# Ordering of the adaLN gate-row sums that run beside the SSD projection phase

A Trainium2 kernel in raw Bass, reviewed for correctness before it was run.

## The reference

~~~python
import math
import jax, jax.numpy as jnp
from jax import lax
import numpy as np
D_MODEL = 2048
BATCH = 1
SEQ = 256
DEPTH = 1
GRID_W = 64
CTX_LEN = 256
EPS = 1e-6
F32 = jnp.float32
SSD_D_INNER = 2048
SSD_HEADDIM = 64
SSD_HEADS = SSD_D_INNER // SSD_HEADDIM
SSD_GROUPS = 4
SSD_STATE = 128
SSD_CHUNK = 128
SSD_CONV = 5
SSD_GN = SSD_GROUPS * SSD_STATE
SSD_XBC = SSD_D_INNER + 2 * SSD_GN
HY_WIDTH = 2048
HY_ORDER = 2
HY_SHORT = 3
HY_EMB = 33
HY_BANDS = (HY_EMB - 1) // 2
HY_FILTER_HIDDEN = 64
HY_DECAY_TARGET = 1e-2
HY_FAST_DECAY_PCT = 0.3
HY_SLOW_DECAY_PCT = 1.5
N_BRANCH = 2
COL_Z = 0
COL_XBC = COL_Z + SSD_D_INNER
COL_DT = COL_XBC + SSD_XBC
COL_HY = COL_DT + 2 * SSD_HEADS
COL_GATE = COL_HY + (HY_ORDER + 1) * HY_WIDTH
IN_COLS = COL_GATE + N_BRANCH * D_MODEL
MOE_GROUPS = 4
MOE_PER_GROUP = 4
MOE_EXPERTS = MOE_GROUPS * MOE_PER_GROUP
MOE_HIDDEN = 512
MOE_TOPK = 2
kernel_name = 'hybrid_ssd_hyena_hmoe_dit_block'
def rmsnorm(x, g):
    xf = x.astype(F32)
    y = xf * lax.rsqrt(jnp.mean(xf * xf, axis=-1, keepdims=True) + EPS)
    return (y * g.astype(F32)).astype(x.dtype)
def modulate(h, shift, scale):
    return h * (1 + scale) + shift
def adaln(cvec, w, b, n):
    m = jax.nn.silu(cvec) @ w[:, :n * D_MODEL] + b[:n * D_MODEL]
    return jnp.split(m[..., None, :], n, axis=-1)
def flip(t):
    return jnp.flip(t, axis=1)
def short_conv(u, w, b, rows):
    bsz, L, C = u.shape
    K = w.shape[0]
    v = u if rows is None else u.reshape(bsz * rows, GRID_W, C)
    out = lax.conv_general_dilated(v, w[:, None, :].astype(u.dtype), window_strides=(1,),
                                   padding=[(K // 2, K // 2)],
                                   dimension_numbers=('NWC', 'WIO', 'NWC'),
                                   feature_group_count=C)
    return out.reshape(bsz, L, C) + b.astype(u.dtype)
def dt_pair(dt_raw, dt_bias):
    bsz, L, _ = dt_raw.shape
    return jax.nn.softplus(dt_raw.astype(F32).reshape(bsz, L, 2, SSD_HEADS) + dt_bias.astype(F32))
def ssd_chunked(xs, dt, a, bm, cm, h0):
    bsz, L, H, P = xs.shape
    G, N, Q = SSD_GROUPS, SSD_STATE, SSD_CHUNK
    R = H // G
    nc = L // Q
    xd = (xs.astype(F32) * dt[..., None]).reshape(bsz, nc, Q, G, R, P)
    ad = (dt * a).reshape(bsz, nc, Q, G, R).transpose(0, 3, 4, 1, 2)
    bc = bm.astype(F32).reshape(bsz, nc, Q, G, N)
    cc = cm.astype(F32).reshape(bsz, nc, Q, G, N)
    acs = jnp.cumsum(ad, axis=-1)
    lower = jnp.tril(jnp.ones((Q, Q), dtype=bool))
    decay_in = jnp.exp(jnp.where(lower, acs[..., :, None] - acs[..., None, :], -jnp.inf))
    cb = jnp.einsum('bclgn,bcsgn->bgcls', cc, bc)
    y_diag = jnp.einsum('bgcls,bgrcls,bcsgrp->bclgrp', cb, decay_in, xd)
    decay_to_end = jnp.exp(acs[..., -1:] - acs)
    chunk_states = jnp.einsum('bcsgn,bgrcs,bcsgrp->cbgrpn', bc, decay_to_end, xd)
    chunk_decay = jnp.exp(acs[..., -1]).transpose(3, 0, 1, 2)
    def step(h, inp):
        s, d = inp
        return d[..., None, None] * h + s, h
    h_final, h_in = lax.scan(step, h0.astype(F32), (chunk_states, chunk_decay))
    y_off = jnp.einsum('bclgn,cbgrpn,bgrcl->bclgrp', cc, h_in, jnp.exp(acs))
    return (y_diag + y_off).reshape(bsz, L, H, P), h_final
def ssd_final_state(xs, dt, a, bm):
    bsz, L, H, P = xs.shape
    G = SSD_GROUPS
    R = H // G
    acs = jnp.cumsum(dt * a, axis=1)
    w = (jnp.exp(acs[:, -1:] - acs) * dt).reshape(bsz, L, G, R)
    return jnp.einsum('blgn,blgr,blgrp->bgrpn', bm.astype(F32), w,
                      xs.astype(F32).reshape(bsz, L, G, R, P))
def gated_rmsnorm(y, z, g):
    bsz, L, _ = y.shape
    yz = (y * jax.nn.silu(z.astype(F32))).reshape(bsz, L, SSD_GROUPS, -1)
    yz = yz * lax.rsqrt(jnp.mean(yz * yz, axis=-1, keepdims=True) + EPS)
    return yz.reshape(bsz, L, SSD_D_INNER) * g.astype(F32)
def hyena_filters(L, lp):
    t = jnp.linspace(0.0, 1.0, L, dtype=F32)
    w = 2 * math.pi * jnp.arange(L, dtype=F32)[:, None] / L
    bands = jnp.linspace(1e-4, HY_BANDS - 1, HY_BANDS, dtype=F32)[None, :]
    feats = jnp.concatenate([t[:, None], jnp.cos(bands * w), -jnp.sin(bands * w)], axis=-1)
    h = jnp.sin(lp['hy_f_freq1'].astype(F32) * (feats @ lp['hy_f_w1'].astype(F32) + lp['hy_f_b1'].astype(F32)))
    h = jnp.sin(lp['hy_f_freq2'].astype(F32) * (h @ lp['hy_f_w2'].astype(F32) + lp['hy_f_b2'].astype(F32)))
    h = (h @ lp['hy_f_w3'].astype(F32)).reshape(L, HY_ORDER, 2, HY_WIDTH)
    max_decay = math.log(HY_DECAY_TARGET) / HY_FAST_DECAY_PCT
    min_decay = math.log(HY_DECAY_TARGET) / HY_SLOW_DECAY_PCT
    deltas = jnp.abs(jnp.linspace(min_decay, max_decay, HY_WIDTH, dtype=F32))
    h = h * jnp.exp(-t[:, None] * deltas[None, :])[:, None, None, :]
    k = jnp.concatenate([h[:, :, 0], jnp.zeros((1, HY_ORDER, HY_WIDTH), F32),
                         jnp.flip(h[1:, :, 1], axis=0)], axis=0)
    k = k / jnp.sum(jnp.abs(k), axis=0, keepdims=True)
    return jnp.fft.rfft(k, n=2 * L, axis=0)
def fft_long_conv(u, kf, bias):
    L = u.shape[1]
    uf = jnp.fft.rfft(u, n=2 * L, axis=1)
    y = jnp.fft.irfft(uf * kf[None], n=2 * L, axis=1)[:, :L]
    return y + u * bias.astype(F32)
def mixer(p, rows, h0f, h0b, lp):
    bsz, L, _ = p.shape
    dtype = p.dtype
    z = p[..., COL_Z:COL_XBC]
    xbc = jax.nn.silu(short_conv(p[..., COL_XBC:COL_DT], lp['ssd_conv_w'], lp['ssd_conv_b'], rows))
    xs = xbc[..., :SSD_D_INNER].reshape(bsz, L, SSD_HEADS, SSD_HEADDIM)
    bm = xbc[..., SSD_D_INNER:SSD_D_INNER + SSD_GN].reshape(bsz, L, SSD_GROUPS, SSD_STATE)
    cm = xbc[..., SSD_D_INNER + SSD_GN:].reshape(bsz, L, SSD_GROUPS, SSD_STATE)
    dt = dt_pair(p[..., COL_DT:COL_HY], lp['ssd_dt_bias'])
    a = -jnp.exp(lp['ssd_a_log'].astype(F32))
    yf, hf = ssd_chunked(xs, dt[:, :, 0], a[0], bm, cm, h0f)
    yb, hb = ssd_chunked(flip(xs), flip(dt[:, :, 1]), a[1], flip(bm), flip(cm), h0b)
    y = yf + flip(yb) + lp['ssd_d'].astype(F32)[:, None] * xs.astype(F32)
    y_ssd = gated_rmsnorm(y.reshape(bsz, L, SSD_D_INNER), z, lp['ssd_norm_g']).astype(dtype)
    kf = hyena_filters(L, lp)
    u3 = short_conv(p[..., COL_HY:COL_GATE], lp['hy_conv_w'], lp['hy_conv_b'], rows).astype(F32)
    v, x1, x2 = jnp.split(u3, 3, axis=-1)
    z2 = x1 * fft_long_conv(v, kf[:, 0], lp['hy_bias'][0])
    y_hy = (x2 * fft_long_conv(z2, kf[:, 1], lp['hy_bias'][1])).astype(dtype)
    gates = jax.nn.sigmoid((p[..., COL_GATE:] + lp['gate_b']).astype(F32)).astype(dtype)
    merged = gates[..., :D_MODEL] * (y_ssd @ lp['w_ssd_out']) + gates[..., D_MODEL:] * (y_hy @ lp['w_hy_out'])
    return merged @ lp['w_o'], hf, hb
def context_states(hc, w_in, conv_w, conv_b, dt_bias, a_log):
    xb_cols = SSD_D_INNER + SSD_GN
    xb = jax.nn.silu(short_conv(hc @ w_in[:, COL_XBC:COL_XBC + xb_cols], conv_w[:, :xb_cols],
                                conv_b[:xb_cols], None))
    bsz, L, _ = xb.shape
    xs = xb[..., :SSD_D_INNER].reshape(bsz, L, SSD_HEADS, SSD_HEADDIM)
    bm = xb[..., SSD_D_INNER:].reshape(bsz, L, SSD_GROUPS, SSD_STATE)
    dt = dt_pair(hc @ w_in[:, COL_DT:COL_HY], dt_bias)
    a = -jnp.exp(a_log.astype(F32))
    h_fwd = ssd_final_state(xs, dt[:, :, 0], a[0], bm)
    h_bwd = ssd_final_state(flip(xs), flip(dt[:, :, 1]), a[1], flip(bm))
    return h_fwd, h_bwd
def hier_moe(h, w_rg, b_rg, w_re, b_re, w_gate, w_up, w_down):
    g_logits = (h @ w_rg).astype(F32) + b_rg.astype(F32)
    g_prob = jax.nn.softmax(g_logits, axis=-1)
    _, g_idx = lax.top_k(g_logits, 1)
    g_w = jnp.take_along_axis(g_prob, g_idx, axis=-1)
    bsz, L, _ = h.shape
    e_logits = ((h @ w_re).astype(F32) + b_re.astype(F32)).reshape(bsz, L, MOE_GROUPS, MOE_PER_GROUP)
    e_in_group = jnp.einsum('blge,blg->ble', e_logits, jax.nn.one_hot(g_idx[..., 0], MOE_GROUPS, dtype=F32))
    e_val, e_idx = lax.top_k(e_in_group, MOE_TOPK)
    e_w = jax.nn.softmax(e_val, axis=-1) * g_w
    expert = g_idx * MOE_PER_GROUP + e_idx
    combine = jnp.sum(jax.nn.one_hot(expert, MOE_EXPERTS, dtype=F32) * e_w[..., None], axis=-2)
    hid = jax.nn.silu(jnp.einsum('bld,edf->blef', h, w_gate)) * jnp.einsum('bld,edf->blef', h, w_up)
    hid = hid * combine.astype(h.dtype)[..., None]
    return jnp.einsum('blef,efd->bld', hid, w_down)
def setup_inputs(seed: int = 0) -> dict:
    key = jax.random.key(seed)
    keys = list(jax.random.split(key, 40))
    def nrm(shape, scale):
        return scale * jax.random.normal(keys.pop(), shape, F32)
    def uni(shape, lo, hi):
        return jax.random.uniform(keys.pop(), shape, F32, lo, hi)
    def dt_bias_init(shape):
        dt0 = jnp.exp(uni(shape, math.log(1e-3), math.log(1e-1)))
        return dt0 + jnp.log(-jnp.expm1(-dt0))
    D = D_MODEL
    return {
        'x': nrm((BATCH, SEQ, D), 1.0),
        'c': nrm((BATCH, D), 1.0),
        'ctx': nrm((BATCH, CTX_LEN, D), 1.0),
        'c_ctx': nrm((D,), 1.0),
        'ada_w': nrm((DEPTH, D, 6 * D), 0.5 * D ** -0.5),
        'ada_b': nrm((DEPTH, 6 * D), 0.02),
        'norm1_g': 1.0 + nrm((DEPTH, D), 0.02),
        'w_in': nrm((DEPTH, D, IN_COLS), D ** -0.5),
        'ssd_conv_w': nrm((DEPTH, SSD_CONV, SSD_XBC), SSD_CONV ** -0.5),
        'ssd_conv_b': nrm((DEPTH, SSD_XBC), 0.02),
        'ssd_dt_bias': dt_bias_init((DEPTH, 2, SSD_HEADS)),
        'ssd_a_log': jnp.log(uni((DEPTH, 2, SSD_HEADS), 1.0, 16.0)),
        'ssd_d': 1.0 + nrm((DEPTH, SSD_HEADS), 0.1),
        'ssd_norm_g': 1.0 + nrm((DEPTH, SSD_D_INNER), 0.02),
        'w_ssd_out': nrm((DEPTH, SSD_D_INNER, D), SSD_D_INNER ** -0.5),
        'hy_conv_w': nrm((DEPTH, HY_SHORT, (HY_ORDER + 1) * HY_WIDTH), HY_SHORT ** -0.5),
        'hy_conv_b': nrm((DEPTH, (HY_ORDER + 1) * HY_WIDTH), 0.02),
        'hy_f_w1': nrm((DEPTH, HY_EMB, HY_FILTER_HIDDEN), HY_EMB ** -0.5),
        'hy_f_b1': nrm((DEPTH, HY_FILTER_HIDDEN), 0.1),
        'hy_f_freq1': 1.0 + nrm((DEPTH, HY_FILTER_HIDDEN), 0.05),
        'hy_f_w2': nrm((DEPTH, HY_FILTER_HIDDEN, HY_FILTER_HIDDEN), HY_FILTER_HIDDEN ** -0.5),
        'hy_f_b2': nrm((DEPTH, HY_FILTER_HIDDEN), 0.1),
        'hy_f_freq2': 1.0 + nrm((DEPTH, HY_FILTER_HIDDEN), 0.05),
        'hy_f_w3': nrm((DEPTH, HY_FILTER_HIDDEN, HY_ORDER * 2 * HY_WIDTH), HY_FILTER_HIDDEN ** -0.5),
        'hy_bias': nrm((DEPTH, HY_ORDER, HY_WIDTH), 0.5),
        'w_hy_out': nrm((DEPTH, HY_WIDTH, D), HY_WIDTH ** -0.5),
        'gate_b': nrm((DEPTH, N_BRANCH * D), 0.02),
        'w_o': nrm((DEPTH, D, D), D ** -0.5),
        'norm2_g': 1.0 + nrm((DEPTH, D), 0.02),
        'moe_w_rg': nrm((DEPTH, D, MOE_GROUPS), D ** -0.5),
        'moe_b_rg': nrm((DEPTH, MOE_GROUPS), 0.01),
        'moe_w_re': nrm((DEPTH, D, MOE_EXPERTS), D ** -0.5),
        'moe_b_re': nrm((DEPTH, MOE_EXPERTS), 0.01),
        'moe_w_gate': nrm((DEPTH, MOE_EXPERTS, D, MOE_HIDDEN), D ** -0.5),
        'moe_w_up': nrm((DEPTH, MOE_EXPERTS, D, MOE_HIDDEN), D ** -0.5),
        'moe_w_down': nrm((DEPTH, MOE_EXPERTS, MOE_HIDDEN, D), MOE_HIDDEN ** -0.5),
        'final_g': 1.0 + nrm((D,), 0.02),
    }
def reference(x, c, ctx, c_ctx, ada_w, ada_b, norm1_g, w_in, ssd_conv_w, ssd_conv_b, ssd_dt_bias,
              ssd_a_log, ssd_d, ssd_norm_g, w_ssd_out, hy_conv_w, hy_conv_b, hy_f_w1, hy_f_b1,
              hy_f_freq1, hy_f_w2, hy_f_b2, hy_f_freq2, hy_f_w3, hy_bias, w_hy_out, gate_b, w_o,
              norm2_g, moe_w_rg, moe_b_rg, moe_w_re, moe_b_re, moe_w_gate, moe_w_up, moe_w_down,
              final_g):
    rows = x.shape[1] // GRID_W
    for i in range(DEPTH):
        last = i == DEPTH - 1
        lp = dict(ssd_conv_w=ssd_conv_w[i], ssd_conv_b=ssd_conv_b[i], ssd_dt_bias=ssd_dt_bias[i],
                  ssd_a_log=ssd_a_log[i], ssd_d=ssd_d[i], ssd_norm_g=ssd_norm_g[i],
                  w_ssd_out=w_ssd_out[i], hy_conv_w=hy_conv_w[i], hy_conv_b=hy_conv_b[i],
                  hy_f_w1=hy_f_w1[i], hy_f_b1=hy_f_b1[i], hy_f_freq1=hy_f_freq1[i],
                  hy_f_w2=hy_f_w2[i], hy_f_b2=hy_f_b2[i], hy_f_freq2=hy_f_freq2[i],
                  hy_f_w3=hy_f_w3[i], hy_bias=hy_bias[i], w_hy_out=w_hy_out[i],
                  gate_b=gate_b[i], w_o=w_o[i])
        moe_args = (moe_w_rg[i], moe_b_rg[i], moe_w_re[i], moe_b_re[i], moe_w_gate[i], moe_w_up[i],
                    moe_w_down[i])
        sh1, sc1, gt1, sh2, sc2, gt2 = adaln(c, ada_w[i], ada_b[i], 6)
        hx = modulate(rmsnorm(x, norm1_g[i]), sh1, sc1)
        if last:
            csh1, csc1 = adaln(c_ctx, ada_w[i], ada_b[i], 2)
            hc = modulate(rmsnorm(ctx, norm1_g[i]), csh1, csc1)
            h0f, h0b = context_states(hc, w_in[i], ssd_conv_w[i], ssd_conv_b[i], ssd_dt_bias[i], ssd_a_log[i])
        else:
            csh1, csc1, cgt1, csh2, csc2, cgt2 = adaln(c_ctx, ada_w[i], ada_b[i], 6)
            hc = modulate(rmsnorm(ctx, norm1_g[i]), csh1, csc1)
            zero_state = jnp.zeros((ctx.shape[0], SSD_GROUPS, SSD_HEADS // SSD_GROUPS, SSD_HEADDIM, SSD_STATE), F32)
            out_c, h0f, h0b = mixer(hc @ w_in[i], None, zero_state, zero_state, lp)
            ctx = ctx + cgt1 * out_c
            ctx = ctx + cgt2 * hier_moe(modulate(rmsnorm(ctx, norm2_g[i]), csh2, csc2), *moe_args)
        out_x, _, _ = mixer(hx @ w_in[i], rows, h0f, h0b, lp)
        x = x + gt1 * out_x
        x = x + gt2 * hier_moe(modulate(rmsnorm(x, norm2_g[i]), sh2, sc2), *moe_args)
    return rmsnorm(x, final_g)
_drawn_inputs = setup_inputs
def setup_inputs(seed=0):
    import zlib
    import numpy as np
    out = dict(_drawn_inputs(seed))
    spreads = {}
    factors = {'ctx': 14.984,
     'c_ctx': 17.811,
     'ada_b': 2.94,
     'norm1_g': 8.0,
     'ssd_conv_b': 64.0,
     'ssd_d': 52.88,
     'ssd_norm_g': 64.0,
     'hy_conv_b': 8.0,
     'hy_f_w1': 2.942,
     'hy_f_b1': 8.0,
     'hy_f_freq1': 8.0,
     'hy_f_b2': 6.619,
     'hy_f_freq2': 8.0,
     'gate_b': 8.0,
     'norm2_g': 6.897,
     'moe_b_rg': 41.731,
     'moe_b_re': 59.369,
     'final_g': 8.649,
     'ssd_a_log': 4.056}
    for name, (base, spread) in spreads.items():
        noise = np.random.default_rng([zlib.crc32(name.encode()), seed]).standard_normal(out[name].shape)
        drawn = base * np.exp(spread * noise) if base else spread * noise
        out[name] = __import__('jax').numpy.asarray(drawn.astype(out[name].dtype))
    for name, factor in factors.items():
        out[name] = (out[name] * factor).astype(out[name].dtype)
    return out
~~~

## The kernel before

This version deadlocked:

~~~text
DeadlockException: Deadlock detected!
simulate(): machine quiescent with 5 timeline(s) still parked — deadlock:
  core 0 I-1429: parked on SemWait { wait: SyncWait { sync_type: semaphore, id: 154, ant_name: Some("p2_grow"), wait_mode: sem_ge_imm, wait_value: Some(4), wait_reg: None }, receive_overhead_ns: 8 }
  core 0 I-2588: parked on SemWait { wait: SyncWait { sync_type: semaphore, id: 140, ant_name: Some("p2_tok_copied"), wait_mode: sem_ge_imm, wait_value: Some(26), wait_reg: None }, receive_overhead_ns: 12 }
  core 0 I-2859: parked on SemWait { wait: SyncWait { sync_type: semaphore, id: 153, ant_name: Some("p2_gsum"), wait_mode: sem_ge_imm, wait_value: Some(4), wait_reg: None }, receive_overhead_ns: 4 }
  core 0 I-3456: parked on SemWait { wait: SyncWait { sync_type: semaphore, id: 97, ant_name: Some("barrier_Pool_Activation_PE_DVE_SP_release"), wait_mode: sem_ge_imm, wait_value: Some(1), wait_reg: None }, receive_overhead_ns: 11 }
  core 0 I-3458: parked on SemWait { wait: SyncWait { sync_type: semaphore, id: 97, ant_name: Some("barrier_Pool_Activation_PE_DVE_SP_release"), wait_mode: sem_ge_imm, wait_value: Some(1), wait_reg: None }, receive_overhead_ns: 0 }
  The program has branches, so an instruction said to be still to come may never run.
[cut]
~~~

Parts that the change does not touch are left out, as marked.

~~~python
import math
from contextlib import ExitStack
import numpy as np
import concourse.bass as bass
from concourse import mybir
F32 = mybir.dt.float32
F32R = mybir.dt.float32r
ACT = mybir.ActivationFunctionType
ALU = mybir.AluOpType
AX_X = mybir.AxisListType.X
ds = bass.ds
P = 128
D = 2048
L = 256
KT = D // P
TT = L // P
GRID_W = 64
ROWS = L // GRID_W
EPS = 1e-6
HEADS, HDIM, GROUPS, STATE, CONV = 32, 64, 4, 128, 5
GH = HEADS // GROUPS
GC = GH * HDIM
XBC = D + 2 * GROUPS * STATE
XB = D + GROUPS * STATE
COL_XBC = D
COL_DT = COL_XBC + XBC
COL_HY = COL_DT + 2 * HEADS
HY_SHORT = 3
COL_GATE = COL_HY + 3 * D
FILT, EMB = 64, 33
EXPERTS, PER, HID = 16, 4, 512
MG = EXPERTS // PER
SUB = 1024
RAW, HL = 8, 4
PADW = GRID_W + 4
XPAD = ROWS * PADW
CPAD = L + 4
CH_X = XPAD - 4
CH_XC = XPAD + CPAD - 4
VEC_ROWS = [("c", KT), ("c_ctx", KT), ("norm1_g", KT), ("ssd_conv_w", CONV * XBC // P), ("ssd_conv_b", XBC // P),
# ... lines 41 to 46 left out
VEC_N = _n
VEC_SLOTS = -(-VEC_N // P)
def shape_constants():
# ... lines 50 to 78 left out
    return {"tri": as32(tri.transpose(1, 0, 2)), "feats": as32(feats.T), "decay": as32(dec),
            "fwd": as32(fwd), "spec": as32(spec), "idft": as32(inv),
            "slots": as32(np.tile(np.arange(P), (P, 1)))}
# ... lines 82 to 147 left out
def build(nc, io, consts):
    ctx = ExitStack()
    with ctx:
# ... lines 151 to 164 left out
        def sem(name):
            return ctx.enter_context(nc.semaphore(name))
# ... lines 167 to 170 left out
        k.psum = [ctx.enter_context(nc.psum_tensor(f"bank{b}", [P, 512], F32)) for b in range(8)]
# ... lines 172 to 235 left out
        AHEAD = 3
# ... lines 237 to 242 left out
        MOD, PROJ = "mod", "proj"
        PROJ_OF = ((0,), (1, 2), (3, 4), (5, 6), (7,))
        PROJ_AT = (8, 6, 6, 6, 4)
# ... lines 246 to 261 left out
        ROT = 1.5 * 2.0 ** 23
        st.done += 64
        with nc.Block() as block:
            @block.sync
            def _(sp):
                sp.dma_start(k.tri[:], consts["tri"]).then_inc(s.in_c, 16)
                for name, n in VEC_ROWS:
# ... lines 269 to 273 left out
                    while r < n:
                        g = VEC_AT[name] + r
                        m = min(n - r, P - g % P)
                        sp.dma_start(rows[g % P:g % P + m, g // P, :], src[r:r + m, :]
                                     ).then_inc(s.in_c if name in ("c", "c_ctx") else s.in_rows, 16)
# ... lines 279 to 305 left out
            def _(pe):
# ... lines 307 to 374 left out
                for g in range(VEC_SLOTS):
                    m = min(P, VEC_N - g * P)
                    pe.transpose(k.psum[5][:, g * P:g * P + m], rows[0:m, g, :],
                                 k.tri[0:m, 0, 0:m]).then_inc(s.colT, 1)
# ... lines 379 to 465 left out
            def _(dve):
# ... lines 467 to 483 left out
                def sine_argument(bank, b, freq):
# ... lines 485 to 491 left out
                    own.own(dve, dve.scalar_tensor_tensor(out=farg[:, 0, :], in0=farg[:, 1, :],
                                                          scalar=-(2 * math.pi - 6.28125),
                                                          in1=farg[:, 0, :], op0=ALU.mult, op1=ALU.add))
                    own.own(dve, dve.tensor_scalar(farg[:, 0, :], farg[:, 0, :], math.pi, -math.pi, ALU.min, ALU.max))
                    dve.sem_inc(s.h1arg, 1)
                dve.wait_ge(s.act, 4)
                dve.tensor_scalar(k.small[:, 4:8], k.small[:, 0:4], 1.0 / D, EPS, ALU.mult,
                                  ALU.add).then_inc(s.norm, 1)
                dve.wait_ge(s.norm, 2)
                own.own(dve, dve.reciprocal(k.small[:, 12:16], k.small[:, 8:12]))
                for t in range(4):
                    ins = dve.tensor_scalar(toks[:, t, :], toks[:, t, :], k.small[:, 12 + t:13 + t], None, ALU.mult)
                    own.own(dve, ins)
                dve.sem_inc(s.norm, 2)
                dve.wait_ge(s.colT, 1 + VEC_SLOTS)
                dve.wait_ge(s.cact, 1)
                dve.tensor_copy(k.vcol[:, 0:VEC_N], k.psum[5][:, 0:VEC_N]).then_inc(s.cols, 1)
                dve.wait_ge(s.cact, 2)
                dve.tensor_tensor(wdt_s[:, :, 64:P], wdt[:], wdt_s[:, :, 0:64].bitcast(F32),
                                  ALU.subtract).then_inc(s.cols, 1)
                dve.wait_ge(s.h1mm, 1)
                sine_argument(k.psum[7][:, 256:512], 0, 1)
                mod_rows(0)
                slab_low(0)
                bias = k.vcol[:, VEC_AT["ada_b"]:VEC_AT["ada_b"] + 2 * KT].rearrange("p (h kt) -> p h kt", h=2)
                gain = k.vcol[:, VEC_AT["norm1_g"]:VEC_AT["norm1_g"] + KT]
                def mod_columns(g):
                    dve.wait_ge(s.mT, g + 1)
                    if g == 0:
                        dve.wait_ge(s.cols, 4)
                    n = TILES1[g]
                    at = slice(FIRST1[g], FIRST1[g] + n)
                    m = k.psum[7][:, 4 * FIRST1[g]:4 * FIRST1[g] + 4 * n].rearrange("p (h b v) -> p h b v", h=2, b=n)
                    dve.tensor_tensor(k.modc[:, :, at, :], m, bias[:, :, at].unsqueeze(3).to_broadcast([P, 2, n, 2]),
                                      ALU.add).then_inc(s.mod, 1)
                    dve.wait_ge(s.mod, 2 * g + 1)
                    dve.scalar_tensor_tensor(out=k.modc[:, 1, at, :], in0=k.modc[:, 1, at, :], scalar=1.0,
                                             in1=gain[:, at].unsqueeze(2).to_broadcast([P, n, 2]), op0=ALU.add,
                                             op1=ALU.mult).then_inc(s.mod, 1)
                    dve.wait_ge(s.mod, 2 * g + 2)
                def modulated(kt):
                    if kt >= 4:
                        dve.wait_ge(s.lo, kt - 3)
                    for v in range(2):
                        dve.tensor_scalar(full[:, kt % 4, v * L:(v + 1) * L], xt[:, v, kt, :],
                                          k.modc[:, 1, kt, v:v + 1], k.modc[:, 0, kt, v:v + 1],
                                          ALU.mult, ALU.add).then_inc(s.fulls, 1)
                def lows(kt):
                    dve.wait_ge(s.fulls, 2 * kt + 2)
                    dve.wait_ge(s.hi, kt + 1)
                    dve.tensor_tensor(k.h_lo[:, :, kt, :], full[:, kt % 4, :].rearrange("p (v n) -> p v n", v=2),
                                      k.h_hi[:, :, kt, :].bitcast(F32), ALU.subtract).then_inc(s.lo, 1)
                dve.wait_ge(s.xt, KT)
                for g in range(LAST1 + 1):
                    if g == 2:
                        dve.wait_ge(s.h1mm, 2)
                        sine_argument(k.psum[7][:, 256:512], 2, 3)
                    mod_columns(g)
                    modulated(FIRST1[g])
                    for kt in range(FIRST1[g], FIRST1[g] + TILES1[g]):
                        if kt + 1 < FIRST1[g] + TILES1[g]:
                            modulated(kt + 1)
                        lows(kt)
                    if g < LAST1:
                        for m in PROJ_OF[g + 1]:
                            slab_low(m)
                        mod_rows(g + 1)
                for j in range(AHEAD):
                    st.split_lo(dve, 1, 8, j)
        pad = place("p2_pad", [P, 2, XPAD + CPAD], at=after("wdt"))
        acc = place("p2_acc", [P, 2, CH_XC], at=after("p2_pad"))
        dtr = place("p3_dt", [P, 4, 64], at=after("wdt") + 6 * 4 * GC)
        adr = place("p3_ad", [P, 4, 64], at=after("p3_dt"))
        bc = place("p3_bc", [P, 5, HEADS], at=after("p3_ad"))
        assert after("p2_acc") <= k.where["p3_dt"][0]
        halves = place("p2_halves", [P, 64], at=after("p3_bc"))
        dtx = place("p2_dtx", [P, 512], at=k.where["wdt"][0])
        ex = place("p3_ex", [P, 8, 64], at=after("p2_dtx"))
        u4 = place("p2_u", [P, 4, 256], at=k.where["ct"][0])
        gacc = place("p2_gacc", [P, 2, 512], at=k.where["ct"][0])
        grow = place("p2_grow", [P, 512], at=k.where["p2_dtx"][0])
        ada_rows = nc.dram_tensor("ada_rows", (1, 4 * D), F32, kind="Internal").ap()
        k.ada_rows = ada_rows[0]
        BESIDE = 2
        order2 = [("x", 1, j) for j in range(8)]
        for i in range(BESIDE, 6):
            for j in range(8):
                order2 += [("x", i, j), ("a", i - BESIDE, j)]
        def beside_src(n):
            kind, i, j = order2[n]
            if kind == "x":
                return xbc_src(i, j)
            return ada_w[:, 2 * j:2 * j + 2, 2 * D + 512 * i:2 * D + 512 * (i + 1)]
        def beside_full(eng, i, pos):
            eng.wait_ge(st.full[pos % RAW], i * 32 + 16 * (st.done // RAW - 1 + pos // RAW))
        s = Box()
        (s.padded, s.conved, s.silud, s.turned, s.tok_copied, s.zeroed,
         s.bc, s.dt_sb, s.dt_tok, s.soft, s.act, s.dts, s.sums, s.rest,
         s.exps, s.gbias, s.gadd, s.gsum, s.grow, k.ada_stored) = sems(
            "p2", "padded", "conved", "silud", "turned", "tok_copied", "zeroed", "bc",
            "dt_sb", "dt_tok", "soft", "act", "dts", "sums", "rest", "exps", "gbias", "gadd", "gsum", "grow", "ada_stored")
        with nc.Block() as block:
            @block.sync
            def _(sp):
                sp.dma_start(bc[:, 0:2, :], io["ssd_dt_bias"].rearrange("a b h -> a (b h)")[0]
                             .partition_broadcast(P).rearrange("p (b h) -> p b h", b=2)).then_inc(s.bc, 16)
                sp.dma_start(bc[:, 2:4, :], io["ssd_a_log"].rearrange("a b h -> a (b h)")[0]
                             .partition_broadcast(P).rearrange("p (b h) -> p b h", b=2)).then_inc(s.bc, 16)
                sp.dma_start(bc[:, 4, :], io["ssd_d"][0].partition_broadcast(P)).then_inc(s.bc, 16)
                for n in range(RAW, len(order2) + RAW):
                    kind, i, j = order2[n - RAW]
                    if kind == "x":
                        sp.wait_ge(st.lo_ready, st.base + 8 * i + j + 1)
                    else:
                        sp.wait_ge(s.gadd, 16 * i + 2 * j + 2)
                    st.load(sp, n, beside_src(n) if n < len(order2) else ada_src(3, n - len(order2)))
            @block.gpsimd
            def _(pool):
                pool.memset(pad[:], 0.0).then_inc(s.zeroed, 1)
                pool.tensor_tensor(halves[:], k.ident[:, 0:64], k.ident[:, 64:P], ALU.add).then_inc(s.zeroed, 1)
                pool.wait_ge(s.rest, 1)
                def start_sum(m):
                    if m >= 2:
                        pool.wait_ge(s.gsum, m - 1)
                    pool.memset(gacc[:, m % 2, :], 0.0).then_inc(s.zeroed, 1)
                    pool.wait_ge(s.zeroed, m + 3)
                    if m:
                        pool.wait_ge(s.gbias, 16 * m)
                    pool.dma_start(gacc[0:1, m % 2, :], io["ada_b"][0:1, 2 * D + 512 * m:2 * D + 512 * (m + 1)]
                                   ).then_inc(s.gbias, 16)
                def store_sum(m):
                    pool.wait_ge(s.grow, m + 1)
                    pool.dma_start(ada_rows[:, 512 * m:512 * (m + 1)], grow[0:1, :]).then_inc(k.ada_stored, 16)
                start_sum(0)
                start_sum(1)
                start_sum(2)
                store_sum(0)
                start_sum(3)
                for m in range(1, 4):
                    store_sum(m)
                pool.wait_ge(k.ada_stored, 64)
            @block.tensor
            def _(pe):
                pe.sem_inc(s.turned, 4)
                def step_tokens():
                    pe.wait_ge(s.zeroed, 2)
                    pe.wait_ge(s.dt_sb, 1)
                    for t in range(4):
                        mm = pe.matmul(k.psum[7][:, t * 64:(t + 1) * 64], dtx[:, t * P:(t + 1) * P], halves[:],
                                       start=True, stop=True)
                    mm.then_inc(s.dt_tok, 1)
                def decay_sums():
                    pe.wait_ge(s.dts, 1)
                    out = k.psum[6][:].rearrange("p (n d h) -> p n d h", n=8, d=2)
                    a = adr[:].rearrange("p t (d h) -> p t d h", d=2)
                    def total(n, d, *terms):
                        for m, (table, t) in enumerate(terms):
                            mm = pe.matmul(out[:, n, d, :], table, a[:, t, d, :], start=(m == 0), stop=(m == len(terms) - 1))
                        return mm
                    for c in range(TT):
                        total(c, 0, (k.upper, c))
                        total(c, 1, (k.lower, c))
                        total(2 + c, 0, (k.below, c))
                        total(2 + c, 1, (k.above, c))
                        for d in range(2):
                            total(6 + c, d, (k.ones, c))
                    total(4, 0, (k.upper, 2))
                    total(4, 1, (k.lower, 2), (k.ones, 3))
                    total(5, 0, (k.upper, 3), (k.ones, 2))
                    total(5, 1, (k.lower, 3))
                    whole = k.psum[7][:, 256:320].rearrange("p (d h) -> p d h", d=2)
                    for d, (first, second) in enumerate(((3, 2), (2, 3))):
                        pe.matmul(whole[:, d, :], k.ones, a[:, first, d, :], start=True, stop=False)
                        mm = pe.matmul(whole[:, d, :], k.ones, a[:, second, d, :], start=False, stop=True)
                    mm.then_inc(s.sums, 1)
                def project(i, p, both, between):
                    pe.wait_ge(s.padded, i * 4 + 2 * p + 2)
                    n = 512 if both else L
                    for q in range(4):
                        j = 4 * p + q
                        pe.wait_ge(st.lo_ready, i * 8 + j + 1 + st.base)
                        for c in range(2):
                            for kk in range(4):
                                kt = 4 * q + kk
                                w = (st.hi(j, 4)[:, kk, c * P:(c + 1) * P], st.lo(j, 4)[:, kk, c * P:(c + 1) * P])
                                h = ((k.h_hi[:, :, kt, :], k.h_lo[:, :, kt, :]) if both else
                                     (k.h_hi[:, 0, kt, :], k.h_lo[:, 0, kt, :]))
                                mm = mm3(pe, k.psum[2 * p + c][:, 0:n], w, h, kt == 0, kt == KT - 1)
                        mm.then_inc(st.w_used, 1)
                        if q in between:
                            between[q]()
                def turn(i, p):
                    pe.wait_ge(s.silud, i * 4 + 2 * p + 4)
                    pe.wait_ge(s.tok_copied, i * 4 + 2 * p + 2)
                    for c in range(2):
                        for t in range(4):
                            tr = pe.transpose(k.psum[4 + 2 * p + c][:, t * P:(t + 1) * P],
                                              k.xbc_act[:, 2 * p + c, t * P:(t + 1) * P], k.ident)
                        tr.then_inc(s.turned, 1)
                def first_turn():
                    pe.wait_ge(s.dt_sb, 1)
                    turn(0, 0)
                def second_turn():
                    pe.wait_ge(s.exps, 1)
                    turn(0, 1)
                def beside_sum(i):
                    pe.wait_ge(s.tok_copied, i * 4 + 6)
                    pe.wait_ge(s.gadd, i * 16 - 16 * BESIDE + 16)
                    pe.matmul(k.psum[4][0:32, :], k.ones[:, 0:32], gacc[:, (i - BESIDE) % 2, :], start=True,
                              stop=True).then_inc(s.gsum, 1)
                def body(i, first=False, last=False, beside=False):
                    project(i, 0, not last, {0: step_tokens, 2: first_turn, 3: decay_sums} if first else {})
                    if not first:
                        turn(i - 1, 1)
                    if beside:
                        beside_sum(i - 1)
                    project(i, 1, not last, {1: second_turn} if first else {})
                    if not last:
                        if beside:
                            pe.wait_ge(s.grow, i - BESIDE)
                        turn(i, 0)
                body(1, first=True)
                for i in range(2, 5):
                    body(i, beside=i > BESIDE)
                body(5, last=True, beside=True)
                pe.wait_ge(s.grow, 3)
                beside_sum(5)
            @block.scalar
            def _(act):
                act.sem_inc(s.padded, 4)
                act.sem_inc(s.silud, 2)
                act.wait_ge(s.zeroed, 1)
                def copy_out(i, p, both):
                    act.wait_ge(st.w_used, i * 8 + 4 * p + 4 + HL + st.base)
                    act.wait_ge(s.conved, i * 4 + 2 * p + 2)
                    for c in range(2):
                        x = pad[:, c, 0:XPAD].rearrange("p (r n) -> p r n", r=ROWS)[:, :, 2:2 + GRID_W]
                        ins = act.activation(x, k.psum[2 * p + c][:, 0:L].rearrange("p (r n) -> p r n", r=ROWS),
                                             ACT.Copy)
                        if both:
                            ins = act.activation(pad[:, c, XPAD + 2:XPAD + 2 + L], k.psum[2 * p + c][:, L:2 * L],
                                                 ACT.Copy)
                        ins.then_inc(s.padded, 1)
                def silu(i, p, both):
                    act.wait_ge(s.conved, i * 4 + 2 * p + 4)
                    if both:
                        act.wait_ge(s.turned, i * 4 + 2 * p + 2)
                    for c in range(2):
                        dst = k.xbc_act[:, 2 * p + c, :] if both else k.ct[:, 2 * p + c, :]
                        x = acc[:, c, 0:XPAD].rearrange("p (r n) -> p r n", r=ROWS)[:, :, 0:GRID_W]
                        ins = act.activation(dst[:, 0:L].rearrange("p (r n) -> p r n", r=ROWS), x, ACT.Silu)
                        if both:
                            ins = act.activation(dst[:, L:2 * L], acc[:, c, XPAD:XPAD + L], ACT.Silu)
                        ins.then_inc(s.silud, 1)
                def softplus():
                    act.wait_ge(s.bc, 48)
                    act.activation(bc[:, 2:4, :], bc[:, 2:4, :], ACT.Exp).then_inc(s.act, 1)
                    act.wait_ge(s.soft, 1)
                    act.activation(u4[:, 1, :], dtr[:].rearrange("p t n -> p (t n)"), ACT.Abs).then_inc(s.act, 1)
                    act.wait_ge(s.act, 2)
                    act.activation(u4[:, 1, :], u4[:, 1, :], ACT.Exp, scale=-1.0).then_inc(s.act, 1)
                    act.wait_ge(s.soft, 2)
                    act.activation(u4[:, 2, :], u4[:, 3, :], ACT.Ln).then_inc(s.act, 1)
                def decay_exps():
                    act.wait_ge(s.rest, 1)
                    for a, b in ((0, 4), (6, 8)):
                        act.activation(ex[:, a:b, :].rearrange("p n h -> p (n h)"), k.psum[6][:, a * 64:b * 64], ACT.Exp)
                    act.activation(ex[:, 4:6, :], ex[:, 4:6, :], ACT.Exp).then_inc(s.exps, 1)
                def split(i, j):
                    beside_full(act, i, 2 * j)
                    act.wait_ge(st.w_used, i * 8 + (j + 1 + st.base))
                    act.activation(k.w_hi[:, j % HL, :], k.raw[:, 2 * j % RAW, :], ACT.Copy).then_inc(st.hi_ready, 1)
                def row(i):
                    act.wait_ge(s.gsum, i - BESIDE + 1)
                    if i > BESIDE:
                        act.wait_ge(k.ada_stored, 16 * (i - BESIDE))
                    act.activation(grow[0:32, :], k.psum[4][0:32, :], ACT.Copy).then_inc(s.grow, 1)
                def body(i, last=False, beside=False):
                    split(i, 0)
                    silu(i - 1, 0, True)
                    for j in (1, 2):
                        split(i, j)
                    copy_out(i - 1, 1, True)
                    for j in (3, 4):
                        split(i, j)
                    silu(i - 1, 1, True)
                    for j in (5, 6):
                        split(i, j)
                    copy_out(i, 0, not last)
                    if beside:
                        row(i - 1)
                    split(i, 7)
                act.wait_ge(st.w_used, 8 + HL)
                copy_out(0, 0, True)
                st.split_hi(act, 1, 8, 3)
                silu(0, 0, True)
                copy_out(0, 1, True)
                st.split_hi(act, 1, 8, 4)
                softplus()
                st.split_hi(act, 1, 8, 5)
                silu(0, 1, True)
                st.split_hi(act, 1, 8, 6)
                decay_exps()
                st.split_hi(act, 1, 8, 7)
                copy_out(1, 0, True)
                for i in range(2, 5):
                    body(i, beside=i > BESIDE)
                body(5, last=True, beside=True)
                silu(5, 0, False)
                copy_out(5, 1, False)
                row(5)
                silu(5, 1, False)
            @block.vector
            def _(dve):
                own = k.own
                dve.sem_inc(s.conved, 2)
                dve.sem_inc(s.tok_copied, 4)
                def conv(i, p, both):
                    dve.wait_ge(s.padded, i * 4 + 2 * p + 6)
                    dve.wait_ge(s.silud, i * 4 + 2 * p + 2)
                    n = CH_XC if both else CH_X
                    tile = i * 4 + 2 * p
                    def w(base, c):
                        return k.vcol[:, ds(tile + (base + c), 1)]
                    for c in range(2):
                        own.inc(dve.tensor_scalar(acc[:, c, 0:n], pad[:, c, 0:n], w(VEC_AT["ssd_conv_w"], c),
                                                  w(VEC_AT["ssd_conv_b"], c), ALU.mult, ALU.add))
                    for tap in range(1, CONV):
                        for c in range(2):
                            dve.wait_ge(own.sem, own.at(1))
                            ins = dve.scalar_tensor_tensor(
                                out=acc[:, c, 0:n], in0=pad[:, c, tap:tap + n],
                                scalar=w(VEC_AT["ssd_conv_w"] + tap * (XBC // P), c), in1=acc[:, c, 0:n],
                                op0=ALU.mult, op1=ALU.add)
                            own.inc(ins)
                    dve.wait_ge(own.sem, own.at())
                    dve.sem_inc(s.conved, 2)
                def tokens(i, p):
                    for c in range(2):
                        dve.wait_ge(s.turned, i * 4 + 2 * p + c + 5)
                        dve.tensor_copy(k.xb[:, :, ds(i * 512 + (2 * p + c) * P, P)],
                                        k.psum[4 + 2 * p + c][:].rearrange("p (t n) -> p t n", t=4)
                                        ).then_inc(s.tok_copied, 1)
                def step_copy():
                    dve.wait_ge(k.steps_done, 1)
                    dve.tensor_copy(dtx[:], k.psum[5][:]).then_inc(s.dt_sb, 1)
                def softplus():
                    dve.wait_ge(s.dt_tok, 1)
                    dve.wait_ge(s.bc, 48)
                    dt3 = dtr[:]
                    flat = dt3.rearrange("p t n -> p (t n)")
                    own.own(dve, dve.tensor_tensor(
                        dt3, k.psum[7][:, 0:256].rearrange("p (t n) -> p t n", t=4),
                        bc[:, 0:2, :].rearrange("p d h -> p (d h)").unsqueeze(1).to_broadcast([P, 4, 64]), ALU.add))
                    dve.sem_inc(s.soft, 1)
                    dve.wait_ge(s.act, 3)
                    own.own(dve, dve.tensor_scalar(u4[:, 3, :], u4[:, 1, :], 1.0, None, ALU.add))
                    dve.sem_inc(s.soft, 1)
                    own.own(dve, dve.tensor_scalar(u4[:, 0, :], u4[:, 3, :], -1.0, None, ALU.add))
                    dve.wait_ge(s.act, 4)
                    own.own(dve, dve.tensor_scalar(u4[:, 3, :], u4[:, 0, :], 0.0, None, ALU.is_equal))
                    own.own(dve, dve.tensor_tensor(u4[:, 2, :], u4[:, 2, :], u4[:, 3, :], ALU.add))
                    own.own(dve, dve.tensor_tensor(u4[:, 0, :], u4[:, 0, :], u4[:, 3, :], ALU.add))
                    own.own(dve, dve.reciprocal(u4[:, 3, :], u4[:, 0, :]))
                    own.own(dve, dve.tensor_tensor(u4[:, 2, :], u4[:, 2, :], u4[:, 3, :], ALU.mult))
                    own.own(dve, dve.tensor_tensor(u4[:, 2, :], u4[:, 2, :], u4[:, 1, :], ALU.mult))
                    own.own(dve, dve.scalar_tensor_tensor(out=flat, in0=flat, scalar=0.0, in1=u4[:, 2, :],
                                                          op0=ALU.max, op1=ALU.add))
                    own.own(dve, dve.scalar_tensor_tensor(
                        out=adr[:], in0=dt3, scalar=-1.0,
                        in1=bc[:, 2:4, :].rearrange("p d h -> p (d h)").unsqueeze(1).to_broadcast([P, 4, 64]),
                        op0=ALU.mult, op1=ALU.mult))
                    dve.sem_inc(s.dts, 1)
                def decay_rest():
                    dve.wait_ge(s.sums, 1)
                    own.own(dve, dve.tensor_copy(u4[:, 0, 0:64], k.psum[7][:, 256:320]))
                    own.own(dve, dve.scalar_tensor_tensor(
                        out=ex[:, 4:6, :], in0=k.psum[6][:, 256:384].rearrange("p (t n) -> p t n", t=2), scalar=-1.0,
                        in1=u4[:, 0, 0:64].unsqueeze(1).to_broadcast([P, 2, 64]), op0=ALU.mult, op1=ALU.add))
                    dve.tensor_scalar(ex[:, 4:6, :], ex[:, 4:6, :], 0.0, None, ALU.min).then_inc(s.rest, 1)
                    dve.wait_ge(s.exps, 1)
                    own.own(dve, dve.tensor_tensor(ex[:, 2:6, :], ex[:, 2:6, :], dtr[:], ALU.mult))
                def split(i, j):
                    dve.wait_ge(st.hi_ready, i * 8 + (j + 1 + st.base))
                    dve.tensor_tensor(k.w_lo[:, j % HL, :], k.raw[:, 2 * j % RAW, :],
                                      k.w_hi[:, j % HL, :].bitcast(F32), ALU.subtract).then_inc(st.lo_ready, 1)
                def beside(i, j):
                    m = i - BESIDE
                    pos = 2 * j + 1
                    beside_full(dve, i, pos)
                    if j == 0:
                        dve.wait_ge(s.gbias, 16 * (m + 1))
                    w = st.slot(pos, 2)
                    for kk in range(2):
                        kt = 2 * j + kk
                        if kt:
                            dve.wait_ge(s.gadd, 16 * m + kt)
                        dve.scalar_tensor_tensor(out=gacc[:, m % 2, :], in0=w[:, kk, :], scalar=k.cpad[:, kt, 0:1],
                                                 in1=gacc[:, m % 2, :], op0=ALU.mult, op1=ALU.add).then_inc(s.gadd, 1)
                def body(i, last=False):
                    for j in range(4):
                        split(i, j)
                        beside(i, j)
                    tokens(i - 1, 0)
                    conv(i - 1, 1, True)
                    for j in range(4, 8):
                        split(i, j)
# ... lines 899 to 947 left out
        VECTORS, PER_PASS = 3, 24
# ... lines 949 to 1223 left out
        LEAD = (CONV - HY_SHORT) // 2
        NB = 31
        def lanes(i):
            return 6 if i < 4 else 7
        with nc.Block() as block:
# ... lines 1229 to 1281 left out
            def _(pe):
# ... lines 1283 to 1338 left out
                def project(b):
                    if b >= 2:
                        pe.wait_ge(s.summed, min(b - 1, 24))
                    if b > 25:
                        pe.wait_ge(s.padded, b - 1)
# ... lines 1344 to 1546 left out
            def _(dve):
# ... lines 1548 to 1655 left out
                def product(n):
# ... lines 1657 to 1661 left out
                    R = P - 1
# ... lines 1663 to 1743 left out
        LIGHT = MG - 1
        MID = 2 * P
        SM = P // 2
# ... lines 1747 to 1796 left out
        PICKED = (2, 0, 1)
        BOTH = 2 * PER
# ... lines 1799 to 1806 left out
        GATE, UP, DOWN = "gate", "up", "down"
# ... lines 1808 to 1838 left out
        with nc.Block() as block:
# ... lines 1840 to 2238 left out
            def _(dve):
# ... lines 2240 to 2344 left out
                do(dve.tensor_tensor(most, eq, hcut.to_broadcast([P, 4]), ALU.is_equal))
                do(dve.tensor_reduce(ctop, counts, AX_X, ALU.min))
                do(dve.tensor_tensor(eq, counts, ctop.to_broadcast([P, 4]), ALU.is_equal))
                do(dve.tensor_tensor(eq, eq, rpri, ALU.mult))
# ... lines 2349 to 2577 left out
def kernel(**inputs):
# ... lines 2579 to 2582 left out
    for name, value in inputs.items():
# ... lines 2584 to 2587 left out
        io[name] = nc.dram_tensor("in_" + name, a.shape, F32, kind="ExternalInput").ap()
    for name, a in shape_constants().items():
        arrays["table_" + name] = a
        consts[name] = nc.dram_tensor("table_" + name, a.shape, F32, kind="ExternalInput").ap()
    io["out"] = nc.dram_tensor("out", (1, L, D), F32, kind="ExternalOutput").ap()
# ... lines 2593 to 2596 left out
~~~

## The change

The projection phase also computes the first gate vector of adaLN. VectorE accumulates `ada_w` slabs scaled by `silu(c)` into `gacc`, a ones matmul sums over partitions into bank 4, ScalarE copies the row out and a DMA stores it to `ada_rows`. Bank 4 is shared with the token transposes, so each sum first waits until the token copies have emptied it. The last column block has no token transposes, so the wait is capped at the total that `tok_copied` reaches in the phase.

~~~diff
--- before.py
+++ after.py
@@ -694,9 +694,9 @@
                 def second_turn():
                     pe.wait_ge(s.exps, 1)
                     turn(0, 1)
                 def beside_sum(i):
-                    pe.wait_ge(s.tok_copied, i * 4 + 6)
+                    pe.wait_ge(s.tok_copied, min(i * 4 + 6, 24))
                     pe.wait_ge(s.gadd, i * 16 - 16 * BESIDE + 16)
                     pe.matmul(k.psum[4][0:32, :], k.ones[:, 0:32], gacc[:, (i - BESIDE) % 2, :], start=True,
                               stop=True).then_inc(s.gsum, 1)
                 def body(i, first=False, last=False, beside=False):
~~~

## The check

The check is the build for the chip, then a run in the instruction-level simulator with its race detector on. The run must end, and the outputs must be finite and agree with the reference within bounds. The ways it can end:

A. it passes
B. a data race: two accesses to the same memory (SBUF, PSUM or DRAM) that nothing orders, a PSUM bank conflict among them
C. a semaphore race: a wait that different increments can meet, or an increment or clear that is not ordered with a wait and can change what the wait sees
D. deadlock or hang: instructions wait on each other for ever, whether the build finds the cycle, the simulator stops, or the run times out
E. NaN or inf turns up in an output or on the way
F. wrong values: finite, but they differ from the reference by more than the check allows
G. a read of memory that was never written or still holds another tile's data, or an access out of bounds
H. the build refuses the kernel: no space, an operand or instruction that the hardware rules do not allow, or a check of the builder such as low-precision accumulation
I. the chip stops the program with an error

## The review, before the run

**Wait against increments (riskiest).** `tok_copied` starts at 4 through `dve.sem_inc(s.tok_copied, 4)`, and each `tokens(i, p)` adds 2. After `tokens(i, 0)` it stands at 4i+6.
- Transposes exist only for blocks 0 to 4. Block 5 goes through `silu(5, p, False)` straight into `k.ct`, and `body(5, last=True)` skips `turn(i, 0)`. The total is therefore 4 + 5·4 = 24.
- The old wait for i=5 was 26, which could never be met. This is the PE park in the report.
- With `min(i * 4 + 6, 24)` the waits are 14, 18, 22 and 24. The first three are unchanged.
- 24 means that `tokens(4, 1)` is done. Its `turn(4, 1)` is earlier in PE's own queue, so no cycle arises.

**Rest of the parked chain.**
- PE next needs `gadd` ≥ 5·16−32+16 = 64. VectorE makes 4·8·2 = 64 increments. The only engines at the release barrier are SP and DVE, and SP's last slot wait is also 64, so the value is reached.
- The matmul raises `gsum` to 4. `row(5)` also needs `ada_stored` ≥ 48, from stores 0 to 2, and those wait on `grow` 1 to 3.
- `row(5)` raises `grow` to 4, so `store_sum(3)` runs and `ada_stored` reaches 64.
- `silu(5, 1, False)` needs `conved` ≥ 26, and 2 + 6·4 = 26. `conv(5, 1)` needs `padded` ≥ 28, which `copy_out(5, 1, False)` supplies before `row(5)`. The phase drains.

**Bank 4.** The cap must not admit an early write. `tokens(4, 0)` is its last VectorE reader, at count 22, and 24 is stricter. Its last ScalarE reader before the final sum is `row(4)`, covered by `pe.wait_ge(s.grow, 3)`. In earlier bodies `pe.wait_ge(s.grow, i - BESIDE)` protects the row before `turn(i, 0)`. Closed.

**`gacc` over `ct`.**
- `gacc` [P,2,512] shares its start with `ct`. `silu(5, 0, False)` covers half 0 and follows `row(4)`, which waited for `gsum` ≥ 3. `silu(5, 1, False)` covers half 1 and follows `row(5)`, with `gsum` ≥ 4. Both last readers are done.
- `u4` lies there too. Pool waits for `s.rest` before its first memset of `gacc`, after the last visible read of `u4`.
- Refills for m=2 and m=3 wait for `gsum` ≥ m−1, which is the previous reader of the same half.

**`grow` over `dtx`.** PE reads `dtx` in `step_tokens`, long before any `gsum`. Each rewrite waits on `ada_stored` for the earlier stores. Safe.

**Raw ring.** Each block i ≥ 2 takes 16 loads over 8 slots. With 64 modulation loads and 8 slabs each for blocks 0 and 1 before it, the fill number is done/8 + 2i − 1 + pos/8. This equals `beside_full`. Refill waits on `lo_ready` or `gadd` match the consumer. Safe.

**Semaphore races.** `tok_copied`, `gadd`, `gsum` and `grow` each have one incrementing engine. The `gbias` and `ada_stored` DMAs are serialised by waits, with one in flight at a time. `bc` waits for all 48.

**Shapes and numerics.** The columns `2 * D + 512 * i` for i=0..3 give the third adaLN vector. The bias enters once, in partition 0 of a zeroed accumulator. The ones matmul has 512 fp32 columns, one bank, with `start=True`. The Trainium skill's PSUM page limits a matmul output to one bank, and this obeys it. Only row 0 of `grow` is stored, and rows 0 to 31 are written.

**Least trust.** The failed run never got past this phase, and the later phases are mostly not shown. They take over the ring with `ada_src(3, ...)` prefetched, `VECTORS, PER_PASS = 3, 24`, and the shared `k.ada_stored` and `k.ada_rows`. An offset in the ring counts there would show as a deadlock, a race or wrong values. The visible constants agree: three remaining vectors of 32 slabs, over four passes, make 24 per pass.

Chances: A 0.66, B 0.09, C 0.03, D 0.10, E 0.01, F 0.07, G 0.02, H 0.01, I 0.01.

Forecast: A

## The result

The version passed the check. It also gave the right result on a Trainium2 chip.

## Why

**What the earlier run decides.** The version before the change ended with five parked timelines. In the code shown, only one wait site matches each of the first three.
- `p2_tok_copied` ≥ 26 is PE in `beside_sum(5)`, since 5·4+6 = 26. The other PE waits on that semaphore reach at most 22.
- `p2_gsum` ≥ 4 is ScalarE in `row(5)`, where `i - BESIDE + 1` is 4.
- `p2_grow` ≥ 4 is GpSimd in `store_sum(3)`.
- The last two sit at the release barrier. By elimination they are SP and VectorE, so both had finished their part of this phase.

In code order, `beside_sum(5)` waits before the matmul that raises `gsum` to 4. `row(5)` waits for that before the copy that raises `grow` to 4. `store_sum(3)` waits for that copy. PE was the head of the chain, and it waited for increments that nobody had left to make.

**The count.** `dve.sem_inc(s.tok_copied, 4)` starts the semaphore at 4, and each `tokens(i, p)` adds 2. Blocks 0 to 4 have token transposes. Block 5 has none: `if not last:` skips `turn(i, 0)`, and `silu(5, p, False)` writes `k.ct`. The total is 4 + 10·2 = 24.

`min(i * 4 + 6, 24)` gives 14, 18, 22 and 24 for i = 2 to 5. The first three are as before, and the fourth can be met. A cap of 25 would have parked PE as before (not run).

**Why the lower wait lets no early write into bank 4.** `turn(i, 0)` fills banks 4 and 5, and `turn(i, 1)` fills banks 6 and 7. The last VectorE read of bank 4 in this phase is in `tokens(4, 0)`, which brings the count to 22. `beside_sum(4)` already waited for 22 earlier in PE's queue, and no transpose goes into bank 4 after it.

The only reader between that point and the last sum is `row(4)`, whose copy raises `grow` to 3. `pe.wait_ge(s.grow, 3)` stands in front of `beside_sum(5)` and orders that read against the new matmul. Had that wait asked for 4, PE would have waited for `row(5)`, which waits for the `gsum` that PE makes afterwards: a true cycle (not run).

**The rest of the chain, once PE moves.**
- `gadd` must reach 5·16 − 32 + 16 = 64. VectorE had finished the phase in the failed run, so its increments were all made.
- `row(5)` needs `ada_stored` ≥ 48, three stores of 16. Stores 0 to 2 wait for `grow` 1 to 3, all raised before `row(5)`.
- `row(5)` raises `grow` to 4, so the fourth store runs and `pool.wait_ge(k.ada_stored, 64)` is met.

**Shared memory.** `grow` has one buffer, and `act.wait_ge(k.ada_stored, 16 * (i - BESIDE))` keeps each row until it is stored. `gacc` has two halves, and `pool.wait_ge(s.gsum, m - 1)` keeps a half until its sum has been read.

`gacc` is placed at the start of `ct`. `silu(5, 0, False)` follows `row(4)`, so sum 2 has read its half. `silu(5, 1, False)` follows `row(5)`, so sum 3 has read the other.

**Not settled.** The call that makes `tokens(4, 1)` lies in lines left out. That the total is 24 follows from the two runs: 26 was not reached, 24 was, and `tokens` adds in twos. Whether the fourth `tok_copied` wait is needed at all was not run. That the later phases are right is shown only by the pass and the chip result.

## On a chip

The run passed with the race detector on, which looks for accesses that nothing orders; whether the order also holds on a chip is a separate question. Here bank 4 is handed over by the `tok_copied`, `gsum` and `grow` waits in the code, and the Trainium skill's PSUM page says that two engines in one bank and quadrant at once raise an error on the chip. The result states that the kernel was also right on a Trainium2 chip, which closes the question for the run made there.

## The review in hindsight

The forecast was right. The deciding step was "The total is therefore 4 + 5·4 = 24", together with following the waits behind it, parked or still to come (`gadd` 64, `gsum` 4, `ada_stored` 48, `grow` 4), until the phase drained. A corrected count alone would not have shown that no second wait stood behind the first. The review also read the barrier entries of the report as SP and VectorE having finished, which backs the value of `gadd`.

"24 is stricter" is right, though the capped wait is not what protects bank 4 in the last sum. `beside_sum(4)` had already waited for 22 in the same PE queue and no transpose into bank 4 follows, so the wait that matters there is `pe.wait_ge(s.grow, 3)`, which the review also quoted. The remaining doubt was placed on later phases, mostly left out above, and the result did not bear it out.

## What to carry to other kernels

When a wait's value is a formula over the loop index, compute it for the last trip and compare it with the total of the increments, since the last trip often skips the work that makes them. When a wait is lowered to break a deadlock, name the read or write that it guarded and find what still orders it. Then follow every other parked wait in the report to its end, because the first stuck engine may hide a second.
